# A change to a kernel

A Trainium2 kernel in raw Bass. Each change is traced through the code before it is run; then its result is given, and at the end why.

## The inputs

From the reference program:

~~~python
D_MODEL = 1024
BATCH = 1
SEQ = 2048
DEPTH = 2
N_A_LAYERS = DEPTH // 2
N_B_LAYERS = DEPTH - N_A_LAYERS
ALPHA = (2.0 * DEPTH) ** 0.25
BETA = (8.0 * DEPTH) ** -0.25
LN_EPS = 1e-5
A_HEADS = 4
A_DQK = D_MODEL // 8
A_DV = D_MODEL // 4
A_CHUNK = 64
A_PROJ = 2 * A_HEADS * A_DQK + 2 * A_HEADS * A_DV + 2 * A_HEADS
A_NORM_EPS = 1e-6
B_WINDOWS = (128, 512, 2048)
B_DILATIONS = (1, 4, 16)
B_GROUPS = 3
B_HEADS = 8
B_HEAD_DIM = 64
B_WIDTH = B_HEADS * B_HEAD_DIM
ROPE_THETA = 10000.0
MOE_GROUPS = 4
MOE_EXPERTS_PER_GROUP = 8
MOE_EXPERTS = MOE_GROUPS * MOE_EXPERTS_PER_GROUP
MOE_TOPK = 2
MOE_HIDDEN = D_MODEL // 4
MOE_BLOCK = 128
kernel_name = "yoco_mlstm_dilated_hmoe_deepnorm_adaln"
_drawn_inputs = setup_inputs
def setup_inputs(seed: int = 0) -> dict:
    key = jax.random.key(seed)
    ks = jax.random.split(key, 24)
    f32 = jnp.float32
    d = D_MODEL
    nrm = lambda k, shp: jax.random.normal(k, shp, f32)
    x = nrm(ks[0], (BATCH, SEQ, d))
    c = nrm(ks[1], (BATCH, d))
    offs = jax.random.randint(ks[2], (BATCH, 1), 0, 1024, dtype=jnp.int32)
    positions = (offs + jnp.arange(SEQ, dtype=jnp.int32)[None, :]).astype(jnp.int32)
    ada_w = nrm(ks[3], (DEPTH, d, 6 * d)) * (0.1 * d ** -0.5)
    ada_b = nrm(ks[4], (DEPTH, 6 * d)) * 0.01
    ln_g = 1.0 + 0.02 * nrm(ks[5], (DEPTH, 2, d))
    ln_b = 0.02 * nrm(ks[6], (DEPTH, 2, d))
    a_w_in = nrm(ks[7], (N_A_LAYERS, d, A_PROJ)) * d ** -0.5
    i_bias = 0.1 * nrm(ks[8], (N_A_LAYERS, A_HEADS))
    f_bias = jnp.linspace(3.0, 6.0, A_HEADS, dtype=f32)[None, :] + 0.1 * nrm(ks[9], (N_A_LAYERS, A_HEADS))
    a_b_gate = jnp.concatenate([i_bias, f_bias], axis=-1)
    a_norm_g = 1.0 + 0.02 * nrm(ks[10], (N_A_LAYERS, A_HEADS * A_DV))
    a_w_out = nrm(ks[11], (N_A_LAYERS, A_HEADS * A_DV, d)) * ((A_HEADS * A_DV) ** -0.5 * BETA)
    b_w_kv = nrm(ks[12], (d, 2 * B_GROUPS * B_WIDTH)) * d ** -0.5
    b_w_q = nrm(ks[13], (N_B_LAYERS, d, B_GROUPS * B_WIDTH)) * d ** -0.5
    b_w_o = nrm(ks[14], (N_B_LAYERS, B_WIDTH, d)) * (B_WIDTH ** -0.5 * BETA)
    moe_w_r1 = nrm(ks[15], (DEPTH, d, MOE_GROUPS)) * d ** -0.5
    moe_b_r1 = 0.01 * nrm(ks[16], (DEPTH, MOE_GROUPS))
    moe_w_r2 = nrm(ks[17], (DEPTH, d, MOE_EXPERTS)) * d ** -0.5
    moe_b_r2 = 0.01 * nrm(ks[18], (DEPTH, MOE_EXPERTS))
    moe_w_gate = nrm(ks[19], (DEPTH, MOE_EXPERTS, d, MOE_HIDDEN)) * d ** -0.5
    moe_w_up = nrm(ks[20], (DEPTH, MOE_EXPERTS, d, MOE_HIDDEN)) * d ** -0.5
    moe_w_down = nrm(ks[21], (DEPTH, MOE_EXPERTS, MOE_HIDDEN, d)) * (MOE_HIDDEN ** -0.5 * BETA)
    return {"x": x, "c": c, "positions": positions, "ada_w": ada_w, "ada_b": ada_b,
            "ln_g": ln_g, "ln_b": ln_b, "a_w_in": a_w_in, "a_b_gate": a_b_gate, "a_norm_g": a_norm_g,
            "a_w_out": a_w_out, "b_w_kv": b_w_kv, "b_w_q": b_w_q, "b_w_o": b_w_o,
            "moe_w_r1": moe_w_r1, "moe_b_r1": moe_b_r1, "moe_w_r2": moe_w_r2, "moe_b_r2": moe_b_r2,
            "moe_w_gate": moe_w_gate, "moe_w_up": moe_w_up, "moe_w_down": moe_w_down}
def setup_inputs(seed=0):
    import zlib
    import numpy as np
    out = dict(_drawn_inputs(seed))
    spreads = {}
    factors = {'ada_b': 3.64, 'a_norm_g': 18.5, 'moe_b_r1': 8.0, 'moe_b_r2': 6.613}
    for name, (base, spread) in spreads.items():
        noise = np.random.default_rng([zlib.crc32(name.encode()), seed]).standard_normal(out[name].shape)
        drawn = base * np.exp(spread * noise) if base else spread * noise
        out[name] = __import__('jax').numpy.asarray(drawn.astype(out[name].dtype))
    for name, factor in factors.items():
        out[name] = (out[name] * factor).astype(out[name].dtype)
    return out
~~~

## The kernel

This version passes the check below. Parts that the changes do not touch are left out, as marked.

~~~python
from contextlib import ExitStack
import numpy as np
import concourse.bass as bass
from concourse import mybir
F32 = mybir.dt.float32
F32R = mybir.dt.float32r
I32 = mybir.dt.int32
U32 = mybir.dt.uint32
ALU = mybir.AluOpType
ACT = mybir.ActivationFunctionType
AX_X = mybir.AxisListType.X
ds = bass.ds
P = 128
D = 1024
S = 2048
DEPTH = 2
NT = S // P
KD = D // P
ALPHA = (2.0 * DEPTH) ** 0.25
LN_EPS = 1e-5
AH, DQK, DV = 4, D // 8, D // 4
# ... lines 22 to 26 left out
G, BH, DH = 3, 8, 64
BW = BH * DH
# ... lines 29 to 33 left out
NE = MG * ME
# ... lines 35 to 39 left out
CH = 512
# ... lines 41 to 62 left out
def settle(eng, waited):
    eng.sem_inc(waited, 1)
def wait_from(eng, sem, count):
    if not (isinstance(count, int) and count <= 0):
        eng.wait_ge(sem, count)
# ... lines 68 to 71 left out
    def step(i, parity, whole):
        for stage, lead in stages:
            if whole or 0 <= i + lead < NT:
                stage(i + lead, (parity + lead) % 2)
# ... lines 76 to 83 left out
    def __init__(self, nc, name):
        self.nc, self.name, self.stack, self.sems = nc, name, ExitStack(), []
    def sb(self, name, shape, dtype=F32):
        return self.stack.enter_context(self.nc.sbuf_tensor(f"{self.name}_{name}", shape, dtype))
    def ps(self, name, shape, dtype=F32):
        return self.stack.enter_context(self.nc.psum_tensor(f"{self.name}_{name}", shape, dtype))
    def sem(self, name):
        s = self.stack.enter_context(self.nc.semaphore(f"{self.name}_{name}"))
        self.sems.append(s.num)
        return s
# ... lines 94 to 105 left out
class RopeTables:
    def __init__(self, nc, d, ph):
        HH = DH // 2
# ... lines 109 to 115 left out
    def load(self, sp):
        d = self.d
        sp.dma_start(self.pos[:, :], d["positions"].rearrange("b (c p) -> p (b c)", p=P), allow_slow_non_contiguous=True).then_inc(self.p_in, 16)
        sp.dma_start(self.freq[:, :], d["consts"][:, C_FREQ:C_FREQ + DH // 2]).then_inc(self.p_in, 16)
    def finish(self, sp):
        sp.wait_ge(self.cs_ready, 1)
        sp.dma_start(self.d["cs"], self.cs[:, :, :, :].rearrange("p a c e -> p (a c e)")).then_inc(self.cs_stored, 16)
        sp.wait_ge(self.cs_stored, 16)
    def sines(self, act):
        act.wait_ge(self.r_ready, 1)
        self.nc.scalar.activation(self.cs[:, :, :, :], self.turns[:, :, :, :], ACT.Sin).then_inc(self.cs_ready, 1)
    def angles(self, dve):
# ... lines 128 to 146 left out
        dve.drain()
        lim = 3.1415925
# ... lines 149 to 155 stand in the diff
        cond = ph.sb("cond", [P, KD])
        ones = ph.sb("ones", [P, 1])
        w = ph.sb("w", [P, WB, KD, CH])
        b = ph.sb("b", [1, WB, CH])
        part = ph.sb("part", [P, 2, CH])
        row = ph.sb("row", [1, 2, CH])
        acc = [ph.ps(f"acc{j}", [P, CH]) for j in range(2)]
        c_in, cond_ready, part_ready = ph.sem("c_in"), ph.sem("cond_ready"), ph.sem("part_ready")
        w_in = [ph.sem(f"w_in{j}") for j in range(WB)]
# ... lines 165 to 180 stand in the diff
                    sp.dma_start(w[:, j, :, :], w_dram[:, :, ds(n * CH, CH)]).then_inc(w_in[j], 16)
# ... lines 182 to 193 stand in the diff
                    act.dma_start(d["mod"][0:1, ds(n * CH, CH)], row[:, j % 2, :]).then_inc(stored[j % 2], 16)
                chunks(act, step)
                for j in range(2):
                    act.wait_ge(stored[j], 16 * NCH // 2 + 16)
            @block.tensor
            def _(pe):
                pe.wait_ge(cond_ready, 1)
                def step(n, j):
                    pe.wait_ge(w_in[j], (n - j) * (32 // WB) + 32)
                    pe.wait_ge(row_ready, n + (WB - 1))
# ... lines 204 to 206 left out
                    pe.wait_ge(part_ready, n + 2)
                    nc.tensor.matmul(out, ones[:, :], part[:, j % 2, :], start=False, stop=True).then_inc(acc_ready, 1)
                chunks(pe, step)
            @block.vector
            def _(dve):
                for j in range(2):
# ... lines 213 to 219 stand in the diff
                    for k in range(KP, KD):
                        last, out = k == KD - 1, part[:, j % 2, :]
                        if k == KP:
                            ins = nc.vector.tensor_scalar(out, w[:, j, k, :], cond[:, k:k + 1], None, ALU.mult)
                        else:
                            ins = nc.vector.scalar_tensor_tensor(out, w[:, j, k, :], cond[:, k:k + 1], out, ALU.mult, ALU.add)
                        if last:
                            ins.then_inc(part_ready, 1)
                        else:
                            dve.drain()
                    dve.wait_ge(acc_ready, n + 1)
                    dve.wait_ge(stored[j % 2], 8 * (n - j % 2) + 16)
                    nc.vector.tensor_tensor(row[:, j % 2, :], acc[j % 2][0:1, :], b[:, j, :], ALU.add).then_inc(row_ready, 1)
# ... lines 233 to 235 left out
        eng.dma_start(cols[:, j, :], d["mod"][l, kind * D:(kind + 1) * D].rearrange("(p k) -> p k", k=KD)).then_inc(sem, 16)
class FirstWeights:
    WK, NPF = 2, KD // 2
    def __init__(self, nc):
        self.w = nc.sbuf_tensor("first_w", [P, self.NPF, self.WK, CH], F32).__enter__()
        self.w_in = [nc.semaphore(f"first_w_in{n}").__enter__() for n in range(self.NPF)]
    def load(self, sp, w_dram, col0):
        rows = w_dram.rearrange("(p k) n -> p k n", k=KD)
        for n in range(self.NPF):
            sp.dma_start(self.w[:, n, :, :], rows[:, n * self.WK:(n + 1) * self.WK, col0:col0 + CH]).then_inc(self.w_in[n], 16)
    def wait(self, eng, n, first):
        eng.wait_ge(self.w_in[n % self.NPF], 16 * (first + n // self.NPF + 1))
def project_qk(nc, d, fw):
    NM = S // MACRO
    NGT = 2 * AH
    WC = 2 * QK + NGT
    RING = AH
    with Phase(nc, "pqk") as ph:
        wst = ph.sb("wst", [P, KD, WC - QK])
        ws = ph.sb("ws", [P, 2, KD, WC], F32R)
        bias = ph.sb("bias", [NGT, 1])
        full = ph.sb("full", [P, KD, MACRO])
        hT = ph.sb("hT", [P, 2, 2, KD, MACRO], F32R)
        out = ph.sb("out", [P, 2 * AH, MACRO])
# ... lines 260 to 265 stand in the diff
        WK = 2
        NP = KD // WK
        wk_in = [ph.sem(f"wk_in{g}") for g in range(NP)]
        h_in, hi_ready, lo_ready = ph.sem("h_in"), ph.sem("hi_ready"), ph.sem("lo_ready")
        w_dram = d["a_w_in"][0].rearrange("(p k) n -> p k n", k=KD)
        def macros(eng, step):
# ... lines 272 to 276 left out
        with nc.Block() as block:
            @block.sync
            def _(sp):
                for g, k in enumerate(range(0, KD, WK)):
# ... lines 281 to 286 stand in the diff
                    tok = ds(m * MACRO, MACRO)
                    sp.wait_ge(q_ev, AH * m + AH)
                    settle(sp, waited)
                    sp.dma_start(d["qkT"][0:AH, :, tok].rearrange("h p t -> p h t"), out[:, 0:AH, :]).then_inc(st_q, 16)
                    sp.wait_ge(k_ev, AH * m + AH)
                    settle(sp, waited)
                    sp.dma_start(d["qkT"][AH:2 * AH, :, tok].rearrange("h p t -> p h t"), out[:, AH:2 * AH, :]).then_inc(st_k, 16)
                    sp.wait_ge(g_ev, m + 1)
# ... lines 295 to 300 stand in the diff
            def _(pe):
                def product(out_bank, cols, j, pieces=None):
                    for k in range(KD):
                        if pieces is not None and k % WK == 0:
                            pe.wait_ge(wlo_ready, pieces + k // WK + 1)
# ... lines 306 to 321 left out
            def _(act):
# ... lines 323 to 326 left out
                def load(m):
                    act.dma_start(full[:, :, :], d["hT"][:, :, ds(m * MACRO, MACRO)].rearrange("k p t -> p k t")).then_inc(h_in, 16)
                load(0)
                for g in range(NP):
                    fw.wait(act, g, 4)
                    rows = slice(g * WK, (g + 1) * WK)
                    nc.scalar.activation(ws[:, 0, rows, 0:QK], fw.w[:, g, :, :], ACT.Copy).then_inc(whi_ready, 1)
                rows_hi(0, 0)
                for g in range(NP):
                    act.wait_ge(wk_in[g], 32)
                    rows = slice(g * WK, (g + 1) * WK)
                    nc.scalar.activation(ws[:, 0, rows, QK:WC], wst[:, rows, :], ACT.Copy).then_inc(whi_ready, 1)
                def step(m, j):
                    if not (isinstance(m, int) and m == NM - 1):
                        act.wait_ge(lo_ready, m + 1)
# ... lines 342 to 347 stand in the diff
                            wait_from(act, st_q, 16 * m)
                        nc.scalar.activation(out[:, h, :], mm[h][:, :], ACT.Copy).then_inc(q_ev, 1)
                macros(act, step)
            @block.vector
            def _(dve):
                def weights_lo(cut, before):
                    for g in range(NP):
                        dve.wait_ge(whi_ready, before + g + 1)
                        rows = slice(g * WK, (g + 1) * WK)
                        raw = wst[:, rows, :] if before else fw.w[:, g, :, :]
                        nc.vector.tensor_tensor(ws[:, 1, rows, cut], raw, ws[:, 0, rows, cut], ALU.subtract).then_inc(wlo_ready, 1)
                def rows_lo(m, j):
                    dve.wait_ge(hi_ready, m + 1)
                    nc.vector.tensor_tensor(hT[:, j, 1, :, :], full[:, :, :], hT[:, j, 0, :, :], ALU.subtract).then_inc(lo_ready, 1)
# ... lines 362 to 365 left out
                def step(m, j):
# ... lines 367 to 372 left out
                        nc.vector.tensor_scalar(out[:, AH + h, :], mm[h][:, :], DQK ** -0.5, None, ALU.mult).then_inc(k_ev, 1)
# ... lines 374 to 379 stand in the diff
def gate_rows(nc, d):
    with Phase(nc, "gr") as ph:
# ... lines 382 to 398 left out
        g_in, c_in, out_done = ph.sem("g_in"), ph.sem("c_in"), ph.sem("out_done")
# ... lines 400 to 475 left out
def mlstm(nc, d, mw):
    with Phase(nc, "ml") as ph:
# ... lines 478 to 480 left out
        og = ph.sb("og", [P, 2, D])
# ... lines 482 to 486 left out
        dk = ph.sb("dk", [P, 2, 2, AH])
# ... lines 488 to 494 stand in the diff
        sc = ph.sb("sc", [P, 2, AH, P])
# ... lines 496 to 501 left out
        ht = ph.sb("ht", [P, 2, AH, DV])
# ... lines 503 to 506 left out
        bN = [ph.ps(f"bN{i}", [P, 2, DV]) for i in range(2)]
        bU = [ph.ps(f"bU{i}", [P, 2, DV]) for i in range(2)]
        c_in, k_ready = ph.sem("c_in"), ph.sem("k_ready")
        qk_in = [ph.sem(f"qk_in{j}") for j in range(2)]
        v_in = [ph.sem(f"v_in{j}") for j in range(2)]
        og_in = [ph.sem(f"og_in{j}") for j in range(2)]
# ... lines 513 to 519 stand in the diff
            def _(sp):
                def load_qk(c, j):
                    wait_from(sp, sc_ready, c - 1)
                    settle(sp, waited)
                    tok = ds(c * P, P)
                    sp.dma_start(q[:, j, :, :], d["qkT"][0:AH, :, tok].rearrange("h p t -> p h t")).then_inc(qk_in[j], 16)
                    sp.dma_start(kT[:, j, :, :], d["qkT"][AH:2 * AH, :, tok].rearrange("h p t -> p h t")).then_inc(qk_in[j], 16)
                def load_v(c, j):
                    wait_from(sp, upd_ready, c - 1)
                    settle(sp, waited)
                    sp.dma_start(v[:, j, :, :].rearrange("p h e -> p (h e)"), d["vo"][ds(c * P, P), 0:D]).then_inc(v_in[j], 16)
                def load_og(c, j):
                    wait_from(sp, y_ready, c - 1)
                    settle(sp, waited)
                    sp.dma_start(og[:, j, :], d["vo"][ds(c * P, P), D:2 * D]).then_inc(og_in[j], 16)
                def store(c, j):
                    sp.wait_ge(y_ready, c + 1)
                    settle(sp, waited)
                    sp.dma_start(d["y"][ds(c * P, P), :], y[:, j, :]).then_inc(stored[j], 16)
                sp.dma_start(rowbm[:, :], d["rowbm"]).then_inc(c_in, 16)
                sp.dma_start(colq[:, :, :, :].rearrange("p c q h -> p (c q h)"), d["colq"]).then_inc(c_in, 16)
                sp.dma_start(decay[:, :, :, :].rearrange("p a h c -> p (a h c)"), d["decay"]).then_inc(c_in, 16)
# ... lines 542 to 548 stand in the diff
                skewed(sp, [(load_v, 2), (load_qk, 3), (load_og, 0), (load_later, 0), (store, -2)])
                for j in range(2):
# ... lines 551 to 557 stand in the diff
                    wait_from(pe, iw_ready, c)
                    wait_from(pe, kw_ready, c)
                    pe.wait_ge(qk_in[j], 16 * (c - j) + 32)
                    for h in range(AH):
                        ins = nc.tensor.matmul(bR[:, h, :], sel[:, h, :], rowbm[:, ds(c * P, P)], start=True, stop=True)
# ... lines 563 to 567 left out
                def numerators(c, j):
# ... lines 569 to 572 left out
                    wait_from(pe, ht_ready, c)
# ... lines 574 to 578 left out
                    for h in range(AH):
                        ins = nc.tensor.matmul(bD[:, AH + h:AH + h + 1], kw[:, j, h, :], ones[:, :], start=True, stop=True)
                    ins.then_inc(num_ready, 1)
                    for h in range(AH):
                        ins = nc.tensor.matmul(bU[h // 2][:, h % 2, :], kw[:, j, h, :], v[:, j, h, :], start=True, stop=True)
                    ins.then_inc(upd_ready, 1)
# ... lines 585 to 591 stand in the diff
                    wait_from(act, sc_ready, c)
                    for h in range(AH):
# ... lines 594 to 602 left out
                def root(c, j):
                    act.wait_ge(v_ready, c + 1)
# ... lines 605 to 611 stand in the diff
                skewed(act, [(weights, 1), (own_weights, 1), (divide, 0), (root, -1)])
            @block.vector
            def _(dve):
                nc.vector.memset(C[:, :, :], 0.0)
# ... lines 616 to 622 stand in the diff
                        ins = nc.vector.scalar_tensor_tensor(C[:, h, :], C[:, h, :], dk[:, j, 1, h:h + 1], bU[h // 2][:, h % 2, :], ALU.mult, ALU.add)
                    ins.then_inc(state_ready, 1)
                def columns(c, j):
                    wait_from(dve, state_ready, c - 1)
                    nc.vector.tensor_copy(cq[:, j, :, :], colq[:, ds(c, 1), :, :])
# ... lines 628 to 657 left out
                def normalise(c, j):
# ... lines 659 to 661 left out
                    for h in range(AH):
                        ins = nc.vector.tensor_scalar(ht[:, j, h, :], ht[:, j, h, :], mv[:, j, h, 0:1], std[:, j, 2, h:h + 1], ALU.subtract, ALU.mult)
# ... lines 664 to 680 stand in the diff
        for stage, lead in stages:
            if 0 <= i + lead < NT:
                stage(i + lead, (i + lead) % 2)
class MixerWeights:
    def __init__(self, nc, stack, l):
        self.l, self.K = l, KD if l == 0 else BW // P
        self.w = stack.enter_context(nc.sbuf_tensor(f"mw{l}_w", [P, self.K, D], F32))
# ... lines 688 to 698 stand in the diff
        pool.wait_ge(self.gain_in, 16)
        nc.gpsimd.tensor_scalar(self.gain[:, :], self.gain[:, :], 1.0, None, ALU.add)
        pool.drain()
        for n, (rows, cut) in enumerate(self.pieces):
            pool.wait_ge(self.w_in[n], 16)
            part = self.w[:, rows, cut]
            nc.gpsimd.tensor_tensor(part, part, self.gain[:, cut].rearrange("p (o n) -> p o n", o=1).to_broadcast([P, 2, CH]), ALU.mult).then_inc(self.wg_ready, 1)
def after_mixer(nc, d, l, mw):
    K = KD if l == 0 else BW // P
    W = K * P
    TB = 4
    with Phase(nc, f"am{l}") as ph:
        w, gain, w_in, gain_in, wg_ready, pieces = mw.w, mw.gain, mw.w_in, mw.gain_in, mw.wg_ready, mw.pieces
        ws = ph.sb("ws", [P, 2, K, D], F32R)
        wr = ph.sb("wr", [P, KD, NR])
        br = ph.sb("br", [1, NR])
        ones = ph.sb("ones", [1, P])
# ... lines 716 to 728 left out
        if l:
# ... lines 730 to 734 left out
            og = ph.sb("og", [P, 2, BW])
# ... lines 736 to 738 left out
        acc = [[ph.ps(f"acc{j}{i}", [P, CH]) for i in range(2)] for j in range(2)]
# ... lines 740 to 745 left out
        y_ready, e_in, e_ready, coef_ready, og2_ready, o_used = (ph.sem(s) for s in ("y_ready", "e_in", "e_ready", "coef_ready", "og2_ready", "o_used"))
# ... lines 747 to 752 left out
        with nc.Block() as block:
# ... lines 754 to 838 left out
            def _(act):
# ... lines 840 to 844 left out
                act.dma_start(norm[:, 0, :], d["ln_g"][l, 0:1, :].to_broadcast([P, D])).then_inc(norm_in, 16)
                act.dma_start(norm[:, 1, :], d["ln_b"][l, 0:1, :].to_broadcast([P, D])).then_inc(norm_in, 16)
                def weights_hi(some):
                    for n in some:
                        rows, cut = pieces[n]
# ... lines 850 to 857 stand in the diff
                def branch_weights(c, j):
                    if c % TB == 0:
                        act.wait_ge(e_in, c // TB + 1)
                        part = coef[:, c // TB % 2, :, :, :]
                        nc.scalar.activation(part, part, ACT.Exp).then_inc(e_ready, 1)
                def third_branch(c, j):
                    q, r = c // TB, c % TB
                    act.wait_ge(coef_ready, q + 1)
                    if c >= 2:
                        act.wait_ge(y_ready, c - 1)
                    for h in range(BH):
                        ins = nc.scalar.activation(og2[:, j, h * DH:(h + 1) * DH], o[:, q % 2, r, 2, h * (DH + 2):h * (DH + 2) + DH], ACT.Copy,
                                                   scale=coef[:, q % 2, r, 2, h:h + 1])
# ... lines 871 to 894 left out
            def _(dve):
                v = nc.vector
                v.memset(ones[:, :], 1.0).then_inc(ones_ready, 1)
# ... lines 898 to 900 left out
                def weights_lo(some):
# ... lines 902 to 908 stand in the diff
                def branch_maxima(c, j):
# ... lines 910 to 921 left out
                def branch_coefs(c, j):
# ... lines 923 to 926 left out
                    part = coef[:, q % 2, :, :, :]
# ... lines 928 to 1006 left out
        before = ph.sb("before", [P, P])
        ones = ph.sb("ones", [P, P])
        tokf = ph.sb("tokf", [P, NT])
        rows = ph.sb("rows", [P, P])
# ... lines 1011 to 1045 left out
        rank, total = ph.ps("rank", [P, NT, NE]), ph.ps("total", [P, NT, NE])
# ... lines 1047 to 1068 left out
            def _(act):
                act.wait_ge(e_in, 1)
                nc.scalar.activation(eg[:, :, :], eg[:, :, :], ACT.Exp).then_inc(e_out, 1)
                act.wait_ge(d_in, 1)
                nc.scalar.activation(ex[:, :], dif[:, :], ACT.Exp).then_inc(d_out, 1)
            @block.tensor
            def _(pe):
                pe.wait_ge(both_ready, 1)
                nc.tensor.matmul(rank[:, :, :], before[:, :], both[:, :, :], start=True, stop=True)
                nc.tensor.matmul(total[:, :, :], ones[:, :], both[:, :, :], start=True, stop=True).then_inc(rank_ready, 1)
                for n in range(2 * NT):
                    pe.wait_ge(hot_ready, n + 1)
                    ins = nc.tensor.matmul(slot[:, :, :], ohr[:, n, :], ohb[:, n, :, :], start=(n == 0), stop=(n == 2 * NT - 1))
                ins.then_inc(slot_acc, 1)
# ... lines 1083 to 1181 left out
def experts(nc, d, l):
    JH = HID // P
    with Phase(nc, f"ex{l}") as ph:
# ... lines 1185 to 1193 left out
        WB = 4
# ... lines 1195 to 1204 left out
        acc = [ph.ps(f"acc{i}", [P, CH]) for i in range(2)]
# ... lines 1206 to 1209 left out
        w_in = ph.sem("w_in")
        gu_in = [ph.sem(f"gu_in{j}") for j in range(WB)]
        wd_in, stored = ([ph.sem(f"{n}{j}") for j in range(2)] for n in ("wd_in", "stored"))
        whi_ready, wlo_ready = ph.sem("whi_ready"), ph.sem("wlo_ready")
        x_in = d["pool_dma"](f"ex{l}")
        views = [d[n][l].rearrange("e (p k) n -> e p k n", p=P) for n in ("moe_w_gate", "moe_w_up", "moe_w_down")]
        with nc.Block() as block:
# ... lines 1217 to 1246 left out
                def step(b, j):
                    if not (isinstance(b, int) and b < 2):
                        pool.wait_ge(htp_ready, b - 1)
                    nc.gpsimd.tensor_copy(tokb[:, j:j + 1], tok[:, ds(b, 1)])
                    pool.drain()
                    nc.gpsimd.indirect_dma_start(out=xg[:, j, :], out_offset=None, in_=d["x1"],
                                                 in_offset=bass.IndirectOffsetOnAxis(ap=tokb[:, j:j + 1], axis=0)).then_inc(x_in[j], 16)
# ... lines 1254 to 1334 left out
                def store(b, j):
                    act.wait_ge(y_dve, b + 2)
                    settle(act, waited)
                    act.dma_start(d["ybuf"][ds(b * P, P), :], y[:, j, :]).then_inc(stored[j], 16)
# ... lines 1339 to 1359 left out
            def _(dve):
# ... lines 1361 to 1371 left out
                def output(b, j):
# ... lines 1373 to 1375 left out
                    for half in range(2):
                        cut = slice(half * CH, (half + 1) * CH)
# ... lines 1378 to 1401 left out
                with dve.Fori(0, (NB - 3) // 2) as i:
                    for j in range(2):
                        step(i * 2 + j + 1, (j + 1) % 2, False, False)
                step(NB - 2, 1, False, False)
# ... lines 1406 to 1411 stand in the diff
        self.nc, self.d, CW = nc, d, self.CW
        self.c, self.cond, self.ones = ph.sb("m_c", [P, KD]), ph.sb("m_cond", [P, KD]), ph.sb("m_ones", [P, 1])
        self.w, self.b = ph.sb("m_w", [P, 2, KD, CW]), ph.sb("m_b", [1, 6 * D])
        self.part, self.row = ph.sb("m_part", [P, 2, CW]), ph.sb("m_row", [1, 2, CW])
        self.acc = ph.ps("m_acc", [P, CW])
        self.m_in, self.m_cond_ready, self.part_ready, self.row_ready, self.acc_ready, self.m_waited = (
            ph.sem(s) for s in ("m_in", "m_cond_ready", "m_part_ready", "m_row_ready", "m_acc_ready", "m_waited"))
        self.w_in, self.row_st = ([ph.sem(f"m_{n}{j}") for j in range(2)] for n in ("w_in", "row_st"))
    def sync_start(self, sp):
        sp.dma_start(self.c[:, :], self.d["c"].rearrange("b (p k) -> (b p) k", k=KD)).then_inc(self.m_in, 16)
        sp.dma_start(self.b[:, :], self.d["ada_b"][1:2, :]).then_inc(self.m_in, 16)
    def sync_stages(self, sp):
        CW, w_dram = self.CW, self.d["ada_w"][1].rearrange("(p k) n -> p k n", k=KD)
        def load(c, j):
            wait_from(sp, self.part_ready, c - 1)
            settle(sp, self.m_waited)
            sp.dma_start(self.w[:, j, :, :], w_dram[:, :, ds(c * CW, CW)]).then_inc(self.w_in[j], 16)
        def store(c, j):
            sp.wait_ge(self.row_ready, c + 1)
            settle(sp, self.m_waited)
            sp.dma_start(self.d["mod"][1:2, ds(c * CW, CW)], self.row[:, j, :]).then_inc(self.row_st[j], 16)
        return [(load, 2), (store, -1)]
    def sync_end(self, sp):
        for j in range(2):
            sp.wait_ge(self.row_st[j], 16 * NT // 2)
    def scalar_start(self, act):
        act.wait_ge(self.m_in, 32)
        self.nc.scalar.activation(self.cond[:, :], self.c[:, :], ACT.Silu).then_inc(self.m_cond_ready, 1)
    def tensor_stages(self, pe):
        def total(c, j):
            pe.wait_ge(self.part_ready, c + 1)
            wait_from(pe, self.row_ready, c)
            self.nc.tensor.matmul(self.acc[0:1, :], self.ones[:, :], self.part[:, j, :], start=True, stop=True).then_inc(self.acc_ready, 1)
        return [(total, 0)]
    def vector_start(self, dve):
        self.nc.vector.memset(self.ones[:, :], 1.0)
        dve.drain()
        dve.wait_ge(self.m_cond_ready, 1)
    def vector_stages(self, dve):
# ... lines 1451 to 1460 left out
        def add_bias(c, j):
            dve.wait_ge(self.acc_ready, c + 1)
            wait_from(dve, self.row_st[j], 8 * (c - j))
            v.tensor_tensor(self.row[:, j, :], self.acc[0:1, :], self.b[:, ds(c * self.CW, self.CW)], ALU.add).then_inc(self.row_ready, 1)
        return [(add_bias, -1), (partial, 0)]
class Combine:
    def __init__(self, nc, d, l, ph, lead=0, x2_used=None):
# ... lines 1468 to 1476 left out
        self.cb_in, self.ysum_ready, self.y_used, self.v_ready, self.std_ready, self.x2_ready, self.waited = (
            ph.sem(s) for s in ("cb_in", "ysum_ready", "y_used", "v_ready", "std_ready", "x2_ready", "cb_waited"))
        self.x1_in, self.stored = ([ph.sem(f"{n}{j}") for j in range(2)] for n in ("x1_in", "stored"))
        self.y_in = d["pool_dma"](f"cb{l}")
    def sync_start(self, sp):
        d, l = self.d, self.l
        sp.dma_start(self.dest[:, :, :].rearrange("p c j -> p (c j)"), d["dest"]).then_inc(self.cb_in, 16)
        sp.dma_start(self.norm[:, 0, :], d["ln_g"][l, 1:2, :].to_broadcast([P, D])).then_inc(self.cb_in, 16)
        sp.dma_start(self.norm[:, 1, :], d["ln_b"][l, 1:2, :].to_broadcast([P, D])).then_inc(self.cb_in, 16)
    def sync_stages(self, sp):
        def load(c, j):
            wait_from(sp, self.x2_ready, c - 1)
            settle(sp, self.waited)
            sp.dma_start(self.x1[:, j, :], self.d["x1"][ds(c * P, P), :]).then_inc(self.x1_in[j], 16)
        def store(c, j):
            sp.wait_ge(self.x2_ready, c + 1)
            settle(sp, self.waited)
            sp.dma_start(self.out[ds(c * P, P), :], self.x2[:, j, :]).then_inc(self.stored[j], 16)
        return [(load, self.lead + 2), (store, self.lead - 1)]
    def sync_end(self, sp):
        for j in range(2):
            sp.wait_ge(self.stored[j], 16 * NT // 2)
# ... lines 1499 to 1516 left out
    def vector_start(self, dve):
        dve.wait_ge(self.cb_in, 48)
# ... lines 1519 to 1547 left out
def combine(nc, d, l):
    RB = 4
# ... lines 1550 to 1562 left out
        x1_in, stored = [ph.sem(f"x1_in{j}") for j in range(RB)], [ph.sem(f"stored{j}") for j in range(2)]
# ... lines 1564 to 1568 left out
                def load(c, j):
                    if c >= RB:
                        sp.wait_ge(z_ready, c - RB + 1)
                    sp.dma_start(x1[:, c % RB, :], d["x1"][c * P:(c + 1) * P, :]).then_inc(x1_in[c % RB], 16)
# ... lines 1573 to 1576 left out
                def store(c, j):
                    sp.wait_ge(x2_ready, c + 1)
                    sp.dma_start(d["out"][0][c * P:(c + 1) * P, :], x2[:, j, :]).then_inc(stored[j], 16)
# ... lines 1580 to 1609 left out
                def total(c, j):
                    dve.wait_ge(y_in[c % RB], 32 * (c // RB) + 32)
                    v.tensor_tensor(z[:, j, :], y[:, c % RB, 0, :], y[:, c % RB, 1, :], ALU.add).then_inc(y_used, 1)
                    dve.drain()
                    dve.wait_ge(x1_in[c % RB], 16 * (c // RB) + 16)
                    v.scalar_tensor_tensor(z[:, j, :], x1[:, c % RB, :], ALPHA, z[:, j, :], ALU.mult, ALU.add).then_inc(z_ready, 1)
# ... lines 1616 to 1627 left out
def project(nc, d, which, fw):
    first_layer = which == "vo"
    turned_in = which in ("v", "q")
    fused, roped_out, modulated = which == "k", which in ("k", "q"), which in ("vo", "q")
    HH = DH // 2
    NBK = 2 * AH * DV // CH if first_layer else G
    WC = NBK * CH
    with Phase(nc, f"p{which}") as ph:
        ws = ph.sb("ws", [P, 2, KD, WC], F32R)
        WK = 2
# ... lines 1638 to 1641 left out
        (c_in, cols_ready, whi_ready, wlo_ready, tp_ready, full_ready, hi_ready, lo_ready, mm_ready, ev, roped_ready, rt_ready, rT_ready, csb_ready, waited) = (
            ph.sem(s) for s in ("c_in", "cols_ready", "whi_ready", "wlo_ready", "tp_ready", "full_ready", "hi_ready", "lo_ready", "mm_ready", "ev",
                                "roped_ready", "rt_ready", "rT_ready", "csb_ready", "waited"))
# ... lines 1645 to 1649 left out
        if roped_out:
            cs = ph.sb("cs", [P, 2, NT, HH])
            csb = ph.sb("csb", [P, 2, HH])
            part = ph.sb("part", [P, 4, G, BH, HH])
            roped = ph.sb("roped", [P, G, BH, 2, HH])
            rT = ph.sb("rT", [P, G, 4, P])
            rt = [ph.ps(f"rt{i}", [P, 4, P]) for i in range(G)]
        else:
# ... lines 1658 to 1664 stand in the diff
        w_dram = w_dram if which in ("k", "v") else w_dram[0]
        out_dram = {"vo": "vo", "k": "kT", "v": "v", "q": "qT"}[which]
        full_st, ones_ready = ph.sem("full_st"), ph.sem("ones_ready")
        w_rows = w_dram.rearrange("(p k) n -> p k n", k=KD)
# ... lines 1669 to 1677 left out
        with nc.Block() as block:
            @block.sync
            def _(sp):
# ... lines 1681 to 1689 left out
                def load(c, j):
                    wait_from(sp, (full_ready if modulated else lo_ready) if turned_in else tp_ready, c - 1)
                    settle(sp, waited)
                    if turned_in:
                        sp.dma_start(xT(j), d["x2T"][:, :, ds(c * P, P)].rearrange("k p t -> p k t")).then_inc(x_in[j], 16)
                    else:
                        sp.dma_start(x[:, j, :], x_dram[ds(c * P, P), :]).then_inc(x_in[j], 16)
                def store(c, j):
                    sp.wait_ge(ev, NBK * c + NBK)
                    settle(sp, waited)
                    sp.dma_start(d[out_dram][ds(c * P, P), :], vo[:, j, :, :].rearrange("p g n -> p (g n)")).then_inc(st[j], 16)
# ... lines 1701 to 1900 left out
def attention(nc, d, mw):
    NBLK = S // P
    PER = NBLK // 2
# ... lines 1904 to 1954 left out
        (c_in, s_ready, m_ready, p_ready, t_ready, pT_act, pT_dve, pv_ready, o_ready) = (
            ph.sem(s) for s in ("c_in", "s_ready", "m_ready", "p_ready", "t_ready", "pT_act", "pT_dve", "pv_ready", "o_ready"))
        in_sem, stored = ([ph.sem(f"{n}{j}") for j in range(2)] for n in ("in", "stored"))
# ... lines 1958 to 1971 left out
                def store(hpi):
                    g, hp, par = hpi // HP, hpi % HP, hpi % 2
                    sp.wait_ge(o_ready, PER * (hpi + 1))
                    src = o[:, par, :, :, :].rearrange("p j h e -> p j (h e)")
                    for s_, t_ in zip(split(src, g), by_block(d["o"][g][:, hp * OW:(hp + 1) * OW], g)):
                        sp.dma_start(t_, s_).then_inc(stored[par], 16)
# ... lines 1978 to 1987 left out
            def _(pool):
                mw.fold_gate(nc, pool)
# ... lines 1990 to 2144 left out
~~~

## The check

Each version is built for the chip and then run in the instruction-level simulator with its race detector on. The run must end, and the outputs must be finite and agree with the reference within bounds. A version can fail by a data race, a semaphore race, a deadlock, NaN or inf, wrong values, a read of memory that it has not written, or a refusal by the build. The simulator fills memory that was never written with NaN and refuses most reads of bytes that still belong to an earlier tile. The race detector takes semaphore waits and drains, with what follows from them, as order. Queue order serves between TensorE's matmuls and transposes, except in the row-tile case below; on another engine it does not order a compute instruction's write after an earlier compute instruction's read, whatever the distance. It also counts as data races, when nothing orders them, two engines on one PSUM bank and 32-partition quadrant, reads included; two matmuls from different row tiles of one tiling mode into one bank and quadrant; and two Pool instructions in which different Q7 cores both read or both write the same 16 partitions, the cores being counted from each operand's start partition. A wait on an engine's compute instruction covers its earlier compute instructions. Most reads of SBUF or PSUM bytes last written under another tensor's name are refused, padding included.

## Change 1, to the kernel above

~~~diff
--- before.py
+++ after.py
@@ -149,7 +149,7 @@
         v.tensor_scalar(turns[:, :, :, :], rem[:, :, :, :], lim, -lim, ALU.min, ALU.max)
         dve.drain().then_inc(self.r_ready, 1)
 def modulation(nc, d, fw):
-    NCH = 6 * D // CH
+    NCH = 2 * D // CH
     WB, KP = 4, KD // 2
     with Phase(nc, "mod") as ph:
         c_sb = ph.sb("c", [P, KD])
@@ -165,16 +165,13 @@
         acc_ready, row_ready = ph.sem("acc_ready"), ph.sem("row_ready")
         stored, waited = [ph.sem(f"stored{j}") for j in range(2)], ph.sem("waited")
         w_dram = d["ada_w"][0].rearrange("(p k) n -> p k n", k=KD)
-        tables = RopeTables(nc, d, ph)
         def chunks(eng, step):
-            with eng.Fori(0, NCH // WB) as i:
-                for j in range(WB):
-                    step(i * WB + j, j)
+            for n in range(NCH):
+                step(n, n % WB)
         with nc.Block() as block:
             @block.sync
             def _(sp):
                 sp.dma_start(c_sb[:, :], d["c"].rearrange("b (p k) -> (b p) k", k=KD)).then_inc(c_in, 16)
-                tables.load(sp)
                 sp.sem_inc(row_ready, WB)
                 def step(n, j):
                     sp.wait_ge(row_ready, n + 1)
@@ -182,12 +179,10 @@
                     sp.dma_start(b[:, j, :], d["ada_b"][0:1, ds(n * CH, CH)]).then_inc(w_in[j], 16)
                 chunks(sp, step)
                 fw.load(sp, d["a_w_in"][0], 2 * QK)
-                tables.finish(sp)
             @block.scalar
             def _(act):
                 act.wait_ge(c_in, 16)
                 nc.scalar.activation(cond[:, :], c_sb[:, :], ACT.Silu).then_inc(cond_ready, 1)
-                tables.sines(act)
                 def step(n, j):
                     act.wait_ge(row_ready, n + (WB + 1))
                     settle(act, waited)
@@ -213,7 +208,6 @@
                     dve.sem_inc(stored[j], 16)
                 nc.vector.memset(ones[:, :], 1.0)
                 dve.drain().then_inc(part_ready, 1)
-                tables.angles(dve)
                 dve.wait_ge(cond_ready, 1)
                 def step(n, j):
                     dve.wait_ge(w_in[j], (n - j) * (32 // WB) + 32)
@@ -260,6 +254,7 @@
         gates = ph.sb("gates", [NGT, MACRO])
         mm = [ph.ps(f"mm{i}", [P, MACRO]) for i in range(RING)]
         gt = ph.ps("gt", [P, MACRO])
+        tables = RopeTables(nc, d, ph)
         whi_ready, wlo_ready, mm_ready, q_ev, k_ev, g_ev, g_done = (
             ph.sem(s) for s in ("whi_ready", "wlo_ready", "mm_ready", "q_ev", "k_ev", "g_ev", "g_done"))
         b_in, st_q, st_k, st_g, waited = (ph.sem(s) for s in ("b_in", "st_q", "st_k", "st_g", "waited"))
@@ -281,6 +276,7 @@
                     sp.dma_start(wst[:, k:k + WK, 0:QK], w_dram[:, k:k + WK, QK:2 * QK]).then_inc(wk_in[g], 16)
                     sp.dma_start(wst[:, k:k + WK, QK:WC - QK], w_dram[:, k:k + WK, A_PROJ - NGT:A_PROJ]).then_inc(wk_in[g], 16)
                 sp.dma_start(bias[:, :], d["a_b_gate"][0].rearrange("(h o) -> h o", o=1)).then_inc(b_in, 16)
+                tables.load(sp)
                 sp.wait_ge(wlo_ready, NP)
                 fw.load(sp, d["b_w_kv"], 0)
                 def store(m, j):
@@ -295,6 +291,7 @@
                     settle(sp, waited)
                     sp.dma_start(d["gates"].rearrange("g h t -> (g h) t")[:, tok], gates[:, :]).then_inc(st_g, 16)
                 macros(sp, store)
+                tables.finish(sp)
                 for s in (st_q, st_k, st_g):
                     sp.wait_ge(s, 16 * NM)
             @block.tensor
@@ -342,6 +339,8 @@
                         settle(act, waited)
                         load(m + 1)
                         rows_hi(m + 1, 1 - j)
+                    else:
+                        tables.sines(act)
                     for h in range(AH):
                         act.wait_ge(mm_ready, 2 * AH * m + h + 1)
                         if h == 0:
@@ -374,6 +373,8 @@
                     dve.wait_ge(g_done, m + 1)
                     wait_from(dve, st_g, 16 * m)
                     nc.vector.tensor_scalar(gates[:, :], gt[0:NGT, :], bias[:, 0:1], None, ALU.add).then_inc(g_ev, 1)
+                    if isinstance(m, int) and m == 0:
+                        tables.angles(dve)
                 macros(dve, step)
 QU, QEM, QWS = range(3)
 NQT = 3
@@ -488,7 +489,6 @@
         sel = ph.sb("sel", [AH, AH, P])
         ident = ph.sb("ident", [P, P])
         causal = ph.sb("causal", [P, P])
-        ng = ph.sb("ng", [P, D])
         ones = ph.sb("ones", [P, 1])
         dw = ph.sb("dw", [P, AH, P])
         iwb = ph.sb("iwb", [P, AH, P])
@@ -513,7 +513,7 @@
         stored = [ph.sem(f"stored{j}") for j in range(2)]
         scores_ready, dwin_ready, dw_ready, iw_ready, kw_ready = (ph.sem(x) for x in ("scores_ready", "dwin_ready", "dw_ready", "iw_ready", "kw_ready"))
         sc_ready, num_ready, upd_ready, state_ready = (ph.sem(x) for x in ("sc_ready", "num_ready", "upd_ready", "state_ready"))
-        rden_ready, ht_ready, hn_ready, ng_done, y_ready, waited = (ph.sem(x) for x in ("rden_ready", "ht_ready", "hn_ready", "ng_done", "y_ready", "waited"))
+        rden_ready, ht_ready, hn_ready, y_ready, waited = (ph.sem(x) for x in ("rden_ready", "ht_ready", "hn_ready", "y_ready", "waited"))
         cq_ready, v_ready, std_ready = ph.sem("cq_ready"), ph.sem("v_ready"), ph.sem("std_ready")
         with nc.Block() as block:
             @block.sync
@@ -542,7 +542,6 @@
                 sp.dma_start(sel[:, :, :], d["consts"][0:AH, C_SEL:C_SEL + AH * P].rearrange("k (h p) -> k h p", h=AH)).then_inc(c_in, 16)
                 sp.dma_start(ident[:, :], d["consts"][:, C_ID:C_ID + P]).then_inc(c_in, 16)
                 sp.dma_start(causal[:, :], d["consts"][:, C_CAUSAL:C_CAUSAL + P]).then_inc(c_in, 16)
-                sp.dma_start(ng[:, :], d["a_norm_g"][0:1, :].to_broadcast([P, D])).then_inc(c_in, 16)
                 def load_later(c, j):
                     if isinstance(c, int) and c == 0:
                         mw.load(sp, d)
@@ -551,7 +550,7 @@
                     sp.wait_ge(stored[j], 16 * NT // 2)
             @block.tensor
             def _(pe):
-                pe.wait_ge(c_in, 16 * 7)
+                pe.wait_ge(c_in, 16 * 6)
                 pe.wait_ge(k_ready, 1)
                 def scores(c, j):
                     wait_from(pe, sc_ready, c)
@@ -585,7 +584,7 @@
                 skewed(pe, [(scores, 1), (numerators, 0)])
             @block.scalar
             def _(act):
-                act.wait_ge(c_in, 16 * 7)
+                act.wait_ge(c_in, 16 * 6)
                 def weights(c, j):
                     act.wait_ge(cq_ready, c + 1)
                     act.wait_ge(scores_ready, c + 1)
@@ -605,7 +604,7 @@
                     nc.scalar.activation(std[:, j, 1, :], std[:, j, 0, :], ACT.Sqrt).then_inc(std_ready, 1)
                 def divide(c, j):
                     act.wait_ge(rden_ready, c + 1)
-                    wait_from(act, ng_done, c - 1)
+                    wait_from(act, y_ready, c - 1)
                     for h in range(AH):
                         ins = nc.scalar.activation(ht[:, j, h, :], bN[h // 2][:, h % 2, :], ACT.Copy, scale=rden[:, j, h:h + 1])
                     ins.then_inc(ht_ready, 1)
@@ -616,7 +615,7 @@
                 nc.vector.memset(n[:, :], 0.0)
                 nc.vector.memset(ones[:, :], 1.0)
                 dve.drain().then_inc(k_ready, 1)
-                dve.wait_ge(c_in, 16 * 7)
+                dve.wait_ge(c_in, 16 * 6)
                 def state(c, j):
                     dve.wait_ge(upd_ready, c + 1)
                     for h in range(AH):
@@ -664,17 +663,10 @@
                     ins.then_inc(hn_ready, 1)
                 def gate(c, j):
                     dve.wait_ge(og_in[j], 8 * (c - j) + 16)
-                    dve.wait_ge(ng_done, c + 1)
-                    nc.vector.tensor_tensor(y[:, j, :], y[:, j, :], og[:, j, :], ALU.mult).then_inc(y_ready, 1)
+                    wait_from(dve, stored[j], 8 * (c - j))
+                    dve.wait_ge(hn_ready, c + 1)
+                    nc.vector.tensor_tensor(y[:, j, :], ht[:, j, :, :].rearrange("p h e -> p (h e)"), og[:, j, :], ALU.mult).then_inc(y_ready, 1)
                 skewed(dve, [(statistics, -1), (own_logs, 1), (gate, -2), (weigh, 1), (denominators, 0), (state, 0), (columns, 2), (normalise, -1)])
-            @block.gpsimd
-            def _(pool):
-                pool.wait_ge(c_in, 16 * 7)
-                def norm_gain(c, j):
-                    pool.wait_ge(hn_ready, c + 1)
-                    wait_from(pool, stored[j], 8 * (c - j))
-                    nc.gpsimd.tensor_tensor(y[:, j, :], ht[:, j, :, :].rearrange("p h e -> p (h e)"), ng[:, :], ALU.mult).then_inc(ng_done, 1)
-                skewed(pool, [(norm_gain, -1)])
 def straight(eng, stages):
     most, least = max(lead for _, lead in stages), min(lead for _, lead in stages)
     for i in range(-most, NT - least):
@@ -688,11 +680,16 @@
         self.gain = stack.enter_context(nc.sbuf_tensor(f"mw{l}_gain", [P, D], F32))
         self.pieces = [(slice(k, k + 2), slice(half * CH, (half + 1) * CH)) for half in range(2) for k in range(0, self.K, 2)]
         self.w_in = [stack.enter_context(nc.semaphore(f"mw{l}_w_in{n}")) for n in range(len(self.pieces))]
+        if l == 0:
+            self.ng = stack.enter_context(nc.sbuf_tensor("mw0_ng", [P, self.K], F32))
+            self.ng_in = stack.enter_context(nc.semaphore("mw0_ng_in"))
         self.gain_in = stack.enter_context(nc.semaphore(f"mw{l}_gain_in"))
         self.wg_ready = stack.enter_context(nc.semaphore(f"mw{l}_wg_ready"))
     def load(self, sp, d):
         w_dram = (d["a_w_out"] if self.l == 0 else d["b_w_o"])[0].rearrange("(p k) n -> p k n", k=self.K)
         sp.dma_start(self.gain[:, :], d["mod"][self.l:self.l + 1, 2 * D:3 * D].to_broadcast([P, D])).then_inc(self.gain_in, 16)
+        if self.l == 0:
+            sp.dma_start(self.ng[:, :], d["a_norm_g"][0].rearrange("(p k) -> p k", k=self.K)).then_inc(self.ng_in, 16)
         for n, (rows, cut) in enumerate(self.pieces):
             sp.dma_start(self.w[:, rows, cut], w_dram[:, rows, cut]).then_inc(self.w_in[n], 16)
     def fold_gate(self, nc, pool):
@@ -850,8 +847,11 @@
                         if l:
                             act.wait_ge(wg_ready, n + 1)
                         else:
+                            act.wait_ge(mw.ng_in, 16)
                             act.wait_ge(w_in[n], 16)
-                        nc.scalar.activation(ws[:, 0, rows, cut], w[:, rows, cut], ACT.Copy).then_inc(whi_ready, 1)
+                            nc.scalar.activation(ws[:, 0, rows.start, cut], w[:, rows.start, cut], ACT.Copy, scale=mw.ng[:, rows.start:rows.start + 1])
+                            rows = slice(rows.start + 1, rows.stop)
+                        nc.scalar.activation(ws[:, 0, rows, cut], w[:, rows, cut], ACT.Copy, scale=1.0 if l else mw.ng[:, rows]).then_inc(whi_ready, 1)
                 def rest_of_weights(c, j):
                     if c == 0 and l == 0:
                         weights_hi(range(HALF, 2 * HALF))
@@ -902,7 +902,12 @@
                     for n in some:
                         rows, cut = pieces[n]
                         dve.wait_ge(whi_ready, n + 1)
-                        v.tensor_tensor(ws[:, 1, rows, cut], w[:, rows, cut], ws[:, 0, rows, cut], ALU.subtract).then_inc(wlo_ready, 1)
+                        if l:
+                            v.tensor_tensor(ws[:, 1, rows, cut], w[:, rows, cut], ws[:, 0, rows, cut], ALU.subtract).then_inc(wlo_ready, 1)
+                        else:
+                            for k in range(rows.start, rows.stop):
+                                ins = v.scalar_tensor_tensor(ws[:, 1, k, cut], w[:, k, cut], mw.ng[:, k:k + 1], ws[:, 0, k, cut], ALU.mult, ALU.subtract)
+                            ins.then_inc(wlo_ready, 1)
                 def rest_of_weights(c, j):
                     if c == 0 and l == 0:
                         weights_lo(range(HALF, 2 * HALF))
@@ -1406,6 +1411,80 @@
                 step(NB - 1, 0, False, True)
                 turned(NB - 1)
                 output(NB - 1, 0)
+class RestOfModulation:
+    CW, PER = 128, 2
+    def __init__(self, nc, d, ph):
+        self.nc, self.d, CW = nc, d, self.CW
+        assert NT * self.PER * CW == 4 * D
+        self.c, self.cond, self.ones = ph.sb("r_c", [P, KD]), ph.sb("r_cond", [P, KD]), ph.sb("r_ones", [P, 1])
+        self.w, self.b = ph.sb("r_w", [P, 2, KD, CW]), ph.sb("r_b", [1, 2, 2, CW])
+        self.part, self.row = ph.sb("r_part", [P, 2, CW]), ph.sb("r_row", [1, 2, CW])
+        self.acc = ph.ps("r_acc", [P, CW])
+        self.r_in, self.r_cond_ready, self.ones_ready, self.part_ready, self.row_ready, self.acc_ready, self.r_waited = (
+            ph.sem(s) for s in ("r_in", "r_cond_ready", "r_ones_ready", "r_part_ready", "r_row_ready", "r_acc_ready", "r_waited"))
+        self.w_in, self.row_st = ([ph.sem(f"r_{n}{s}") for s in range(2)] for n in ("w_in", "row_st"))
+    def cut(self, n):
+        return ds(n * self.CW + 2 * D, self.CW)
+    def sync_start(self, sp):
+        sp.dma_start(self.c[:, :], self.d["c"].rearrange("b (p k) -> (b p) k", k=KD)).then_inc(self.r_in, 16)
+    def sync_stages(self, sp):
+        w_dram = self.d["ada_w"][0].rearrange("(p k) n -> p k n", k=KD)
+        def load(c, j):
+            for s in range(2):
+                n = c * 2 + s
+                wait_from(sp, self.part_ready, n - 1)
+                settle(sp, self.r_waited)
+                if s == 0:
+                    wait_from(sp, self.row_ready, n - 2)
+                    settle(sp, self.r_waited)
+                sp.dma_start(self.w[:, s, :, :], w_dram[:, :, self.cut(n)]).then_inc(self.w_in[s], 16)
+                sp.dma_start(self.b[:, j, s, :], self.d["ada_b"][0:1, self.cut(n)]).then_inc(self.w_in[s], 16)
+        def store(c, j):
+            for s in range(2):
+                n = c * 2 + s
+                sp.wait_ge(self.row_ready, n + 1)
+                settle(sp, self.r_waited)
+                sp.dma_start(self.d["mod"][0:1, self.cut(n)], self.row[:, s, :]).then_inc(self.row_st[s], 16)
+        return [(load, 0), (store, -1)]
+    def sync_end(self, sp):
+        for s in range(2):
+            sp.wait_ge(self.row_st[s], 16 * NT)
+    def scalar_start(self, act):
+        act.wait_ge(self.r_in, 16)
+        self.nc.scalar.activation(self.cond[:, :], self.c[:, :], ACT.Silu).then_inc(self.r_cond_ready, 1)
+    def tensor_stages(self, pe):
+        def total(c, j):
+            if isinstance(c, int) and c == 0:
+                pe.wait_ge(self.ones_ready, 1)
+            for s in range(2):
+                n = c * 2 + s
+                pe.wait_ge(self.part_ready, n + 1)
+                wait_from(pe, self.row_ready, n)
+                self.nc.tensor.matmul(self.acc[0:1, :], self.ones[:, :], self.part[:, s, :], start=True, stop=True).then_inc(self.acc_ready, 1)
+        return [(total, -1)]
+    def vector_start(self, dve):
+        self.nc.vector.memset(self.ones[:, :], 1.0).then_inc(self.ones_ready, 1)
+        dve.wait_ge(self.r_cond_ready, 1)
+    def vector_stages(self, dve):
+        v = self.nc.vector
+        def partial(c, j):
+            for s in range(2):
+                n = c * 2 + s
+                dve.wait_ge(self.w_in[s], 32 * c + 32)
+                wait_from(dve, self.acc_ready, n - 1)
+                out = self.part[:, s, :]
+                v.tensor_scalar(out, self.w[:, s, 0, :], self.cond[:, 0:1], None, ALU.mult)
+                for k in range(1, KD):
+                    dve.drain()
+                    ins = v.scalar_tensor_tensor(out, self.w[:, s, k, :], self.cond[:, k:k + 1], out, ALU.mult, ALU.add)
+                ins.then_inc(self.part_ready, 1)
+        def add_bias(c, j):
+            for s in range(2):
+                n = c * 2 + s
+                dve.wait_ge(self.acc_ready, n + 1)
+                wait_from(dve, self.row_st[s], 16 * c)
+                v.tensor_tensor(self.row[:, s, :], self.acc[0:1, :], self.b[:, j, s, :], ALU.add).then_inc(self.row_ready, 1)
+        return [(add_bias, -1), (partial, 0)]
 class LaterModulation:
     CW = 6 * D // NT
     def __init__(self, nc, d, ph):
@@ -1658,7 +1737,7 @@
             VC = CH if first_layer else BH * VW
             vo = ph.sb("vo", [P, 2, NBK, VC])
         cb = Combine(nc, d, 0, ph, lead=3, x2_used=tp_ready) if fused else None
-        lm = LaterModulation(nc, d, ph) if which == "v" else None
+        lm = LaterModulation(nc, d, ph) if which == "v" else RestOfModulation(nc, d, ph) if first_layer else None
         x = cb.x2 if fused else ph.sb("x", [P, 2, D])
         x_dram = d["x"][0] if first_layer else d.get("x2")
         w_dram, col0 = {"vo": (d.get("a_w_in"), 2 * QK), "k": (d.get("b_w_kv"), 0), "v": (d.get("b_w_kv"), QW), "q": (d.get("b_w_q"), 0)}[which]
~~~

### Trace

1. Hunks in order:
- `modulation`: `NCH` goes from 12 to 4, `Fori` becomes a static loop, and `RopeTables` with its four calls leaves.
- `project_qk`: `RopeTables` is built here. `load` follows the bias DMA, `angles` follows DVE macro 0, `sines` is in ACT's last macro, `finish` follows the stores.
- `mlstm`: `ng`, `ng_done` and the Pool block go, `c_in` falls to 6 × 16, `divide` waits on `y_ready`, and `gate` reads `ht`.
- `MixerWeights`: `ng` [128, 8] and `ng_in` for layer 0.
- `after_mixer`: the hi and lo splits scale by `ng`.
- `RestOfModulation`: new buffers `r_c`, `r_cond`, `r_ones`, `r_w`, `r_b`, `r_part`, `r_row`, PSUM `r_acc`, and eleven semaphores.
- `project`: `lm` is this class for "vo".

2. `modulation` counts. `w_in[j]` wants `(n - j) * 8 + 32` = 32 for n = 0..3, and one trip posts two DMAs, so 32 arrives. `row_ready` starts at 4; SP needs n + 1 = 1..4 and PE n + 3 = 3..6. PE at n = 3 needs two additions, which DVE makes for n = 0 and 1. `stored[j]` starts at 16; DVE at n = 2 wants 8·2 + 16 = 32, the store of n = 0. The end wait `16 * NCH // 2 + 16` is 48 = 16 + two stores. Counts agree.

3. Who needs columns 2D..6D of `mod` row 0, and when? `mw.load` reads 2D:3D in `mlstm`. `mlstm` reads `d["vo"]`, so "vo" ran earlier. In `project_qk`, `fw.wait(act, g, 4)` waits for the fifth load, the four before it being the v and o columns, so "vo" also precedes `project_qk`. The rest is stored in "vo", whose `sync_end` waits 16·16 on each `row_st`. Whether "vo" itself reads only kinds 0 and 1 is on a left-out line; 2·D covers exactly those two.

4. `RopeTables` in `project_qk`. Writer of `pos` and `freq` is `tables.load`, on `p_in`. DVE runs `angles` under `isinstance(m, int) and m == 0`. Could m = 0 arrive as a register, so `r_ready` never rises and `sines` hangs? `macros` is left out; ACT's `m == NM - 1` test and DVE's counts fit a peeled first and last trip, but the lines are unseen.
Given m = 0 as an int, `angles` needs only `p_in`, and `sines` at m = NM - 1 waits on a DVE event three or so macros old. `finish` waits `cs_ready` after the last stores, which need nothing from it. No cycle appears. `cs` is next wanted by the roped phases "k" and "q".

5. Space here: `wst` 16640, `ws` 66048 and first weights 16384 bytes are fixed; `full`, `hT`, `out` and `gates` go by `MACRO`, whose value is left out. At 512 they are 16384 + 65536 + 16384 + 2048, a total of 199424 plus `bias`. About 208 KiB is about 212,800, leaving about 13,400. `cs` and `turns` at 2·16·32·4 = 4096 each take 8192. The table list is left out, so the total cannot be formed. This stays a risk.

6. `mlstm`, `c_in`: the remaining DMAs are rowbm, colq, decay, sel, ident, causal, six in all. The removed Pool block held two waits: `hn_ready, c + 1` and `stored[j], 8 * (c - j)`. Both reappear in `gate`. For c = 2, j = 0, 16 means the store of y(0) is complete; for c = 15, j = 1, 112 is seven stores.

7. Is `ht[j]` free when `divide(c)` overwrites it? The last reader is now `gate(c - 2)`, which raises `y_ready` to c - 1; `wait_from(act, y_ready, c - 1)` is that value. Could this newly close a loop? On DVE in trip i, `gate(i - 2)` stands before `denominators(i)`, and `divide(i)` already waits for `rden_ready` i + 1. `gate(i - 2)` needs `normalise(i - 2)`, of DVE trip i - 1, and `store(i - 4)`, of SP trip i - 2. SP trip i - 2 asks `load_qk(i + 1)` for `sc_ready` i and `load_v(i)` for `upd_ready` i - 1, earlier-trip results. So the order is acyclic. The in-place `normalise` write is ordered before `gate` by `hn_ready`.

8. Mathematics of the fold. `y` loses the factor `a_norm_g`; gating is elementwise, so the factor moves to the row of `a_w_out`. `w` uses `"(p k) n -> p k n"` with k = 8, and `ng` uses `"(p k) -> p k"`: row 8p + k on both. Hi is Copy(w·ng); lo is `(w mult ng) subtract hi`. The sum is w·ng. `gain` is along columns and does not meet it.

9. Operands there. For a piece `slice(0, 2)` the first ACTIVATE takes `ng[:, 0:1]`, then `rows = slice(1, 2)` gives `ng[:, 1:2]`, also [128, 1]. The Trainium skill's ScalarE page allows a per-partition pointer scale. `whi_ready` rises on the second, which covers the first. DVE has no wait on `ng_in`, but ACT waited for it before `whi_ready`, and DVE waits `n + 1`. For l = 1 the conditional expression never evaluates `mw.ng`.

10. `RestOfModulation` buffers. Load n waits `part_ready` n - 1: partial n - 2, the last reader of `w[:, s]`. For c = 5: n = 10 waits 9. `b[:, j, s]` was read by `add_bias(c - 2)`; `row_ready` n - 2 = 8 at c = 5 is additions 0..7, c - 2 = 3 included. `w_in[s]` gets 32 per c and is waited at `32 * c + 32`; the next load on it follows that partial. `part[:, s]` waits `acc_ready` n - 1, matmuls 0..n - 2. `r_acc` is overwritten only after `row_ready` n. `row[:, s]` waits `16 * c`, the stores before c. The last: c = 15, n = 31, columns 31·128 + 2048 = 6016..6143, the end of 6D.

11. `ones`: if the trip for c = 0 runs with a register, PE skips `ones_ready`. Is the memset then unordered? `part_ready, n + 1` comes from a later DVE instruction, and that wait covers the earlier memset. Each accumulation step on `out` has a `dve.drain()` in front, and the scalar `cond` follows `r_cond_ready`.

12. Progress in trip i. DVE `add_bias(i - 1)` needs PE `total(i - 1)`, also of trip i, which needs `partial(i - 1)` of trip i - 1. For s = 1 PE waits `row_ready` 2i - 1, made by `add_bias` s = 0 of the same call. SP `load(i)` needs `partial(i - 1)`; `store(i - 1)` needs `add_bias(i - 1)`. Alone, this makes progress. `LaterModulation` had `total` at lead 0, so one trip of slack is gone; where these stages stand among the main stages is left out. No printed line closes a loop.

13. Legality. `add_bias` has one PSUM input and one SBUF input. The fp32 product is [1, 128]. SBUF grows by about 12 KiB and PSUM by one tensor in "vo"; neither total can be formed.

14. Weighing: no fault follows from a printed line. The riskiest new access is `divide` overwriting `ht[:, j]`, closed by `wait_from(act, y_ready, c - 1)`. What remains is unseen space in `project_qk` and "vo" (H), then the stage order in "vo" (D). The forecast is that the version passes.

Verdict before the run: it passes the check (chance of passing: 72 in 100).

### Result

The version passed the check.

## Why change 1 passed

A near version deadlocked:

~~~text
DeadlockException: Deadlock detected!
simulate(): machine quiescent with 11 timeline(s) still parked — deadlock:
  Core 0: DVE waits for PE, PE waits for DVE.
  The program has branches, so an instruction said to be still to come may never run.
  Core 0: DVE is stuck at I-1903 (TensorScalarPtr, kernel.py:1475): pvo_r_acc_ready (Sem150) is 1 and must be >= 2. PE I-848 (Matmult, kernel.py:1462) would add 1, but PE is stuck at it; 14 more instructions would add to it.
[cut]
~~~

From that version to this one:

~~~diff
--- before.py
+++ after.py
@@ -1434,7 +1434,8 @@
                 n = c * 2 + s
                 wait_from(sp, self.part_ready, n - 1)
+                settle(sp, self.r_waited)
                 if s == 0:
                     wait_from(sp, self.row_ready, n - 2)
-                settle(sp, self.r_waited)
+                    settle(sp, self.r_waited)
                 sp.dma_start(self.w[:, s, :, :], w_dram[:, :, self.cut(n)]).then_inc(self.w_in[s], 16)
                 sp.dma_start(self.b[:, j, s, :], self.d["ada_b"][0:1, self.cut(n)]).then_inc(self.w_in[s], 16)
@@ -1484,5 +1485,5 @@
                 wait_from(dve, self.row_st[s], 16 * c)
                 v.tensor_tensor(self.row[:, s, :], self.acc[0:1, :], self.b[:, j, s, :], ALU.add).then_inc(self.row_ready, 1)
-        return [(partial, 0), (add_bias, -1)]
+        return [(add_bias, -1), (partial, 0)]
 class LaterModulation:
     CW = 6 * D // NT
~~~

The easiest place to break is the order of stages on DVE in `RestOfModulation`. In trip i, `partial(i, s=1)` has n = 2i + 1 and waits `acc_ready` 2i. The matmul that supplies it is n = 2i − 1, which waits `row_ready` 2i − 1, raised by `add_bias(i - 1)` with s = 0. So `add_bias` has to precede `partial` in the trip, and `return [(add_bias, -1), (partial, 0)]` does that.

The near version returned `[(partial, 0), (add_bias, -1)]`. At i = 1, s = 1, n = 3 the wait is `acc_ready` ≥ 2. The message shows exactly this: DVE is stuck on a TensorScalarPtr with `pvo_r_acc_ready` at 1, needing 2, and the PE Matmult that would add 1 is stuck. That matmul is n = 1. It needs `part_ready` 2, already passed by partials 0 to 2, and `row_ready` 1, which only the later `add_bias(0)` raises. PE's wait on `row_ready` is therefore derived from the code, not printed.

The rule comes from the code: an engine runs its stages in list order, so a wait must not depend on a stage later in the same engine's trip. The moved `settle` lines do not enter this cycle.

On a chip. No chip run of this version is shown, and a pass in the simulator leaves that open.

The trace in hindsight. The forecast was right. One count is off: step 6 gives the removed Pool block two waits, but the diff shows a third, `pool.wait_ge(c_in, 16 * 7)`, which covered the load of `ng` and goes with it, so nothing is lost. Step 12 decided it: `add_bias(i - 1)` needs only matmuls whose partials belong to trip i − 1, and the s = 1 matmul needs the s = 0 addition of the same call. It relied on the list order without naming the reverse order as fatal; step 10 held the other half, `acc_ready` n − 1.

Steps 3, 4, 5, 12 and 13 rested partly on left-out lines: which `mod` columns "vo" reads, how `macros` peels, `MACRO` and the table list, the main stages of "vo", and the space totals. The pass settles for the checker that m = 0 does not hang `sines`, that space suffices in `project_qk` and "vo", and that the merged stages progress.

To carry over. When a software-pipelined stage set is given several sub-steps per trip with a single accumulator, write out each engine's stage order for trip 1 with both sub-steps, and check that no wait in an earlier-listed stage depends, through the other engine, on a later-listed stage of the same trip.
